# A change to a kernel

A Trainium2 kernel in Tile. Each change is traced through the code before it is run; then its result is given, and at the end why.

## The inputs

From the reference program:

~~~python
D_MODEL = 1024
BATCH = 1
SEQ = 512
DEPTH = 2
GRID_W = 64
CTX_LEN = 256
RET_HEADS = 4
RET_DK = 64
RET_DV = 128
RET_CHUNK = 128
RET_QK_W = RET_HEADS * RET_DK
RET_V_W = RET_HEADS * RET_DV
NA_HEADS = 8
NA_DH = 64
NA_KH = 8
NA_KW = 16
NA_W = NA_HEADS * NA_DH
MLA_HEADS = 8
MLA_Q_RANK = 256
MLA_KV_RANK = 256
MLA_NOPE = 64
MLA_ROPE = 32
MLA_DV = 64
MLA_V_W = MLA_HEADS * MLA_DV
D_FF = 4 * D_MODEL
ROPE_BASE = 10000.0
Q_BLOCK = 128
EPS = 1e-5
DEEPNORM_ALPHA = (2 * DEPTH) ** 0.25
DEEPNORM_BETA = (8 * DEPTH) ** -0.25
IN_SPLITS = (RET_QK_W, RET_QK_W, RET_V_W, RET_V_W, RET_V_W, NA_W, NA_W, NA_W,
             MLA_Q_RANK, MLA_KV_RANK, MLA_ROPE, D_MODEL, D_MODEL, D_MODEL)
IN_WIDTH = sum(IN_SPLITS)
kernel_name = 'hybrid_retention_natten_mla_dit_block'
_drawn_inputs = setup_inputs
def setup_inputs(seed: int = 0) -> dict:
    key = jax.random.key(seed)
    ks = jax.random.split(key, 24)
    f32 = jnp.float32
    L = DEPTH
    D = D_MODEL
    def nrm(k, shape, s):
        return s * jax.random.normal(k, shape, f32)
    base_decay = -(5.0 + jnp.arange(RET_HEADS, dtype=f32)) * float(np.log(2.0))
    return {
        'x': nrm(ks[0], (BATCH, SEQ, D), 1.0),
        'c': nrm(ks[1], (BATCH, D), 1.0),
        'ctx': nrm(ks[2], (BATCH, CTX_LEN, D), 1.0),
        'c_ctx': nrm(ks[3], (D,), 1.0),
        'w_ada': nrm(ks[4], (L, D, 6 * D), 0.5 * D ** -0.5),
        'b_ada': nrm(ks[5], (L, 6 * D), 0.01),
        'w_in': nrm(ks[6], (L, D, IN_WIDTH), D ** -0.5),
        'ret_log_decay': base_decay + nrm(ks[7], (L, 2, RET_HEADS), 0.1),
        'ret_gn_gain': 1.0 + nrm(ks[8], (L, RET_V_W), 0.02),
        'na_rpb': nrm(ks[9], (L, NA_HEADS, 2 * NA_KH - 1, 2 * NA_KW - 1), 0.1),
        'mla_q_norm': 1.0 + nrm(ks[10], (L, MLA_Q_RANK), 0.02),
        'mla_w_qup': nrm(ks[11], (L, MLA_Q_RANK, MLA_HEADS * (MLA_NOPE + MLA_ROPE)), MLA_Q_RANK ** -0.5),
        'mla_kv_norm': 1.0 + nrm(ks[12], (L, MLA_KV_RANK), 0.02),
        'mla_w_kvup': nrm(ks[13], (L, MLA_KV_RANK, MLA_HEADS * (MLA_NOPE + MLA_DV)), MLA_KV_RANK ** -0.5),
        'w_branch_ret': nrm(ks[14], (L, RET_V_W, D), DEEPNORM_BETA * RET_V_W ** -0.5),
        'w_branch_na': nrm(ks[15], (L, NA_W, D), DEEPNORM_BETA * NA_W ** -0.5),
        'w_branch_mla': nrm(ks[16], (L, MLA_V_W, D), DEEPNORM_BETA * MLA_V_W ** -0.5),
        'w_out': nrm(ks[17], (L, D, D), DEEPNORM_BETA * D ** -0.5),
        'w_ff1': nrm(ks[18], (L, D, D_FF), D ** -0.5),
        'w_ff2': nrm(ks[19], (L, D_FF, D), DEEPNORM_BETA * D_FF ** -0.5),
        'ln_gain': 1.0 + nrm(ks[20], (L, 2, D), 0.02),
        'ln_bias': nrm(ks[21], (L, 2, D), 0.01),
    }
def setup_inputs(seed=0):
    import zlib
    import numpy as np
    out = dict(_drawn_inputs(seed))
    spreads = {}
    factors = {'ctx': 5.032,
     'c_ctx': 4.182,
     'b_ada': 6.997,
     'ret_log_decay': 26.352,
     'ret_gn_gain': 8.0,
     'na_rpb': 64.0,
     'mla_q_norm': 8.0,
     'mla_w_qup': 8.0,
     'mla_kv_norm': 8.0,
     'mla_w_kvup': 5.608,
     'w_branch_na': 5.199,
     'w_branch_mla': 5.796,
     'ln_bias': 2.685}
    for name, (base, spread) in spreads.items():
        noise = np.random.default_rng([zlib.crc32(name.encode()), seed]).standard_normal(out[name].shape)
        drawn = base * np.exp(spread * noise) if base else spread * noise
        out[name] = jnp.asarray(drawn.astype(out[name].dtype))
    for name, factor in factors.items():
        out[name] = (out[name] * factor).astype(out[name].dtype)
    return out
~~~

## The kernel

This version passes the check below. Parts that the changes do not touch are left out, as marked.

~~~python
import math
from contextlib import ExitStack
import concourse.bass as bass
import concourse.tile as tile
from concourse import mybir
# ... lines 6 to 11 stand in the diff
PSUM = bass.MemoryType.PSUM
DEPTH = 2
D = 1024
KT = D // 128
NX = 512
NZ = 256
GW = 64
EPS = 1e-5
ALPHA = (2 * DEPTH) ** 0.25
# ... lines 21 to 27 stand in the diff
WANT = ((4.0, 2.0, 4.0), (4.0, 2.0, 4.0))
class Units:
    def __init__(self):
        self.index = {}
        self.blocks = []
    def add(self, key, block):
        self.index[key] = len(self.blocks)
        self.blocks.append(block)
OFF = {}
_o = 0
for _n, _w in (("rq", 256), ("rk", 256), ("rv", 512), ("gf", 512), ("gb", 512), ("nq", 512), ("nk", 512),
# ... lines 39 to 41 left out
def unit_index():
    keys = []
    for l in range(DEPTH):
        keys += [(l, "ada", c) for c in range(48)]
        for n, c in (("rq", 2), ("rk", 2), ("nq", 4), ("nk", 4), ("pq", 2), ("pkv", 2), ("pkr", 1),
# ... lines 47 to 57 left out
    return {k: i for i, k in enumerate(keys)}
def pack_weights(inp):
    import numpy as np
    idx = unit_index()
    out = np.zeros((len(idx), 128, 1024), np.float32)
    def fm(w):
        k = w.shape[0] // 128
        return w.reshape(k, 128, w.shape[1]).transpose(1, 0, 2).reshape(128, -1)
    swap = np.concatenate([np.arange(16, 32), np.arange(16)])
    for l in range(DEPTH):
        wi, wa = inp["w_in"][l], inp["w_ada"][l]
# ... lines 69 to 75 stand in the diff
                put((n, i), fm(wi[:, s : s + 128]))
        kr = wi[:, OFF["pkr"] : OFF["pkr"] + 32]
        put(("pkr", 0), fm(np.concatenate([kr, kr[:, swap], kr, kr[:, swap]], axis=1)))
        for n in ("rv", "gf", "gb", "nv"):
            for i in range(2):
                s = OFF[n] + 256 * i
                for j in range(2):
                    put((n, i, j), fm(wi[512 * j : 512 * j + 512, s : s + 256]))
        q = inp["mla_w_qup"][l].reshape(256, 8, 96)
        q = np.concatenate([q, q[:, :, 64:][:, :, swap]], axis=2)
        for i in range(2):
            put(("qup", i), q[:, 4 * i : 4 * i + 4].reshape(2, 128, 4, 128).transpose(1, 2, 0, 3).reshape(128, -1))
        kv = inp["mla_w_kvup"][l].reshape(256, 8, 128)
        kn = kv[:, :, :64].reshape(256, 512)
        put(("kup", 0), kn.reshape(2, 128, 4, 128).transpose(1, 2, 0, 3).reshape(128, -1))
        for i in range(2):
            put(("vup", i), fm(kv[:, 4 * i : 4 * i + 4, 64:].reshape(256, 256)))
        for b, n in enumerate(("w_branch_ret", "w_branch_na", "w_branch_mla")):
            w = inp[n][l]
            for i in range(4):
                put(("br", b, i), w[:, 256 * i : 256 * i + 256].reshape(4, 128, 2, 128).transpose(1, 2, 0, 3).reshape(128, -1))
        for i in range(8):
            put(("out", i), fm(inp["w_out"][l][:, 128 * i : 128 * i + 128]))
        for j in range(8):
            for i in range(4):
                s = 512 * j + 128 * i
                put(("ff1", j, i), fm(inp["w_ff1"][l][:, s : s + 128]))
                w = inp["w_ff2"][l][512 * j : 512 * j + 512, 256 * i : 256 * i + 256]
                put(("ff2", j, i), w.reshape(4, 128, 2, 128).transpose(1, 2, 0, 3).reshape(128, -1))
    return out
SP_BADA, SP_GN, SP_QN, SP_KN, SP_LNG, SP_LNB, SP_LD = 0, 48, 52, 54, 56, 72, 88
SP_N = 96
def pack_small(inp):
    import numpy as np
    out = np.zeros((DEPTH, 128, SP_N), np.float32)
    def col(v):
        return v.reshape(-1, 128).T
    for l in range(DEPTH):
        out[l, :, SP_BADA : SP_BADA + 48] = col(inp["b_ada"][l])
        out[l, :, SP_GN : SP_GN + 4] = col(inp["ret_gn_gain"][l])
        out[l, :, SP_QN : SP_QN + 2] = col(inp["mla_q_norm"][l])
        out[l, :, SP_KN : SP_KN + 2] = col(inp["mla_kv_norm"][l])
        out[l, :, SP_LNG : SP_LNG + 16] = col(inp["ln_gain"][l].reshape(-1))
        out[l, :, SP_LNB : SP_LNB + 16] = col(inp["ln_bias"][l].reshape(-1))
        out[l, :, SP_LD : SP_LD + 8] = inp["ret_log_decay"][l].reshape(1, 8)
    return out
NA_START = (0, 8, 24, 32)
def pack_bias(rpb):
    import numpy as np
    out = np.full((DEPTH, 8, 2, 128, 2, 256), NEG, np.float32)
    for b in range(4):
        qc, qr = np.divmod(np.arange(128), 8)
        kc, kr = np.divmod(np.arange(256), 8)
        qcol, kcol = 16 * b + qc, NA_START[b] + kc
        start = np.clip(qcol - 8, 0, GW - 16)
        inside = (kcol[None] >= start[:, None]) & (kcol[None] < start[:, None] + 16)
        dr = kr[None] - qr[:, None] + 7
        dc = np.clip(kcol[None] - qcol[:, None] + 15, 0, 30)
        out[:, :, b // 2, :, b % 2, :] = np.where(inside, rpb[:, :, dr, dc], np.float32(NEG))
    return out.reshape(DEPTH, 8, 2, 128, 512)
TAB_N = 9
def tables():
    import numpy as np
    def ang(rot):
        t = np.arange(NX)
        n = rot // 4
        inv = (np.float32(10000.0) ** (-2.0 * np.arange(n, dtype=np.float32) / np.float32(rot // 2))).astype(np.float32)
        row, col = (t // GW).astype(np.float32), (t % GW).astype(np.float32)
        a = np.concatenate([row[:, None] * inv, col[:, None] * inv], axis=-1).astype(np.float32)
        return np.cos(a).T.astype(np.float32), np.sin(a).T.astype(np.float32)
    tab = np.zeros((TAB_N, 128, 512), np.float32)
    c, s = ang(64)
    tab[0] = np.concatenate([c, c, c, c], axis=0)
    tab[1] = np.concatenate([-s, s, -s, s], axis=0)
    c, s = ang(32)
    cos, sin = np.concatenate([c, c], axis=0), np.concatenate([-s, s], axis=0)
    sc = np.float32(MLA_SCALE)
    tab[2, :64] = sc
    tab[2, 64:96], tab[2, 96:] = cos * sc, sin * sc
    tab[3, 64:96], tab[3, 96:] = cos, sin
    p = np.arange(128, dtype=np.float32)[:, None]
    j = np.arange(256, dtype=np.float32)[None]
    tab[4, :, :256], tab[4, :, 256:] = np.maximum(j - p, 0), np.maximum(128 + p - j, 0)
    tab[5, :, :256], tab[5, :, 256:] = j >= p, j <= 128 + p
    tab[6, :, :256], tab[6, :, 256:] = j + 1, 256 - j
    tab[7, :, :128] = np.eye(128)
    for i in range(2):
        tab[7, :, 130 + i] = (255 - (128 * i + p))[:, 0]
        tab[7, :, 132 + i] = (128 * i + p)[:, 0]
    return tab
class Fill:
    def __init__(self):
        self.urgent = []
        self.jobs = []
        self.credit = 0.0
    def step(self):
        for queue in (self.urgent, self.jobs):
            while queue:
                c = next(queue[0], None)
                if c is not None:
                    return c
                queue.pop(0)
# ... lines 178 to 186 left out
    def finish(self, gen):
        if gen in self.urgent:
            self.urgent.remove(gen)
        for _ in gen:
            pass
    def rest(self):
        while self.step() is not None:
            pass
class Pending:
    def __init__(self):
        self.queue = []
    def add(self, gen):
        self.queue.append(gen)
    def step(self):
        while self.queue:
            if next(self.queue[0], "end") != "end":
                return
            self.queue.pop(0)
    def rest(self):
        while self.queue:
            self.step()
# ... lines 208 to 214 stand in the diff
    dbls = ctx.enter_context(tc.tile_pool(name="dbls", bufs=N_DBL))
    sgls = ctx.enter_context(tc.tile_pool(name="sgls", bufs=N_SGL))
    pts_ = ctx.enter_context(tc.tile_pool(name="pts", bufs=N_PT))
    fts = ctx.enter_context(tc.tile_pool(name="fts", bufs=N_FT))
# ... lines 219 to 225 stand in the diff
    ps_t = ctx.enter_context(tc.tile_pool(name="ps_t", bufs=1, space=PSUM))
    ps_o = ctx.enter_context(tc.tile_pool(name="ps_o", bufs=1, space=PSUM))
    count = [0]
    def nm(s):
        count[0] += 1
        return f"{s}_{count[0]}"
    def dbl(s="d"):
        return dbls.tile([128, 1024], F32, tag="dbl", name=nm(s))
    def sgl(s="s"):
        return sgls.tile([128, 512], F32, tag="sgl", name=nm(s))
    def ft(s="f"):
        return fts.tile([128, 512], F32, tag="ft", name=nm(s))
    def bank_d():
        return ps_d.tile([128, 512], F32, tag="pd", name=nm("pd"))
    def bank_s():
        return ps_s.tile([128, 1024], F32, tag="pss", name=nm("pss"))
    def bank_t():
        return ps_t.tile([128, 1024], F32, tag="pst", name=nm("pst"))
    def bank_o():
        return ps_o.tile([128, 512], F32, tag="pso", name=nm("pso"))
    class Turns:
        def __init__(self, alloc):
            self.alloc, self.left = alloc, []
        def __call__(self):
# ... lines 250 to 252 left out
            return self.left.pop(0)
    def tiny(n=4):
        return small.tile([128, 8], F32, tag="tiny", bufs=12, name=nm("tiny"))[:, :n]
    def R(ap):
        return ap.bitcast(F32R)
    act, dve, pool, pe, sync = nc.scalar, nc.vector, nc.gpsimd, nc.tensor, nc.sync
    fill, pend = Fill(), Pending()
    deferred = []
    def hi_of(dst, src, scale=1.0):
# ... lines 262 to 269 stand in the diff
        sync.dma_start(t, sp[l])
        spt.append(t)
    ctab = const.tile([128, 136], F32, name="ctab")
    sync.dma_start(ctab, tab[7, :, :136])
    ident = ctab[:, :128]
    half = const.tile([128, 4], F32, name="half")
    dve.memset(half, -0.5)
    ones = const.tile([128, 1], F32, name="ones")
    dve.memset(ones, 1.0 / D)
    def load(*key):
        raw = wraw.tile([128, 1024], F32, tag="wraw", name=nm("wraw"))
        sync.dma_start(raw, wu[IDX[key]])
        return raw
    turn = [0]
    def weight(*key, own=False):
        raw = load(*key)
        if own:
            w = (dbl("w"), dbl("w"))
        else:
            t = wsp.tile([128, 2, 1024], F32, tag="wsp", name=nm("wsp"))
            w = (t[:, 0], t[:, 1])
        hi_of(w[0], raw)
        turn[0] ^= 1
        lo_of(w[1], raw, w[0], pool if turn[0] else dve)
        return w
    def weight_part(key, off, n):
        raw = sgl("wpr")[:, :n]
        sync.dma_start(raw, wu[IDX[key]][:, off : off + n])
        w = (dbl if n > 256 else sgl)("wp").rearrange("p (t n) -> p t n", t=2)
        w = (w[:, 0, :n], w[:, 1, :n])
        hi_of(w[0], raw)
        lo_of(w[1], raw, w[0])
        return w
    def mm3(ps, a, b, start, stop):
        pe.matmul(ps, R(a[0]), R(b[0]), start=start, stop=False)
        pe.matmul(ps, R(a[0]), R(b[1]), start=False, stop=False)
        pe.matmul(ps, R(a[1]), R(b[0]), start=False, stop=stop)
    def cut(pair, cols):
        return (pair[0][:, cols], pair[1][:, cols])
    def fm(ps, w, off, h, ks, nk):
        for k in ks:
            o = off + 128 * k
            mm3(ps, cut(w, slice(o, o + 128)), h[k], k == 0, k == nk - 1)
    def fm_groups(w, off, groups, nk):
        r = []
        for h, n in groups:
            p = bank_d()[:, :n]
# ... lines 317 to 360 stand in the diff
        return [t[:, i * n : (i + 1) * n] for i in range(t.shape[-1] // n)]
    def new_operand(n, nk):
        if n == 512:
            return [tuple(halves(dbl("op"), 512)) for _ in range(nk)]
        if nk == 1:
            return [tuple(halves(sgl("op"), 256))]
        r = []
        for _ in range(nk // 2):
            a = halves(dbl("op"), 256)
            r += [(a[0], a[1]), (a[2], a[3])]
        return r
    def new_tiles(n, nk):
        r = []
        while len(r) < nk:
            r += halves(dbl("t"), n)
        return r[:nk]
# ... lines 377 to 379 left out
    def affine_split(pair, src, scale, shift, eng):
        t = sgl("mh")[:, : src.shape[-1]]
        dve.tensor_scalar(t, src, scale, shift, op0=ALU.mult, op1=ALU.add)
        act.activation(R(pair[0]), src, AF.Identity, scale=scale, bias=shift)
        lo_of(pair[1], t, pair[0], eng)
    def transposed(src, nkt, ps):
# ... lines 386 to 388 left out
        t = pts_.tile([128, 1536], F32, tag="pt", name=nm("pt"))[:, : 256 * nkt].rearrange("p (k q) -> p k q", q=256)
# ... lines 390 to 394 left out
    def soft(p, src, nmax, scale):
        s = tiny(2)
        act.activation(p, src, AF.Exp, bias=nmax, scale=scale, accum_out=s[:, 0:1])
        dve.reciprocal(s[:, 1:2], s[:, 0:1])
        dve.tensor_scalar(p, p, s[:, 1:2], 0.0, op0=ALU.mult, op1=ALU.add)
# ... lines 400 to 420 left out
    def token_major(ps, lhs, ws, nk_unit, nk):
        for k in range(nk):
# ... lines 423 to 427 left out
            pe.matmul(ps, R(a[0]), R(w[1][:, o : o + 256]), start=False, stop=k == nk - 1)
# ... lines 429 to 432 left out
    def plain_item(get, pst, finish):
# ... lines 434 to 444 left out
        def s1():
            st["pt"] = transposed(st["p"], 4, pst())
        def s2():
            o = bank_o()
            for i in range(2):
                weighted(o[:, 256 * i : 256 * i + 256], st["v"], st["pt"][2 * i : 2 * i + 2])
# ... lines 451 to 454 left out
    def pipeline(items, lags, want):
        n = len(items)
        for t in range(n + lags[-1]):
            due = deferred[:]
            del deferred[:]
            for s, lag in enumerate(lags):
                if 0 <= t - lag < n:
                    items[t - lag][s]()
                fill.feed(want / len(lags))
            for d in due:
                d()
        while deferred:
            deferred.pop(0)()
    def token_sums(cols):
        ps = bank_o()
        for terms, c in cols:
            for i, t in enumerate(terms):
# ... lines 472 to 476 left out
    class Normed:
        def __init__(self, l, gain, n, banks):
            self.g = [spt[l][:, gain + i : gain + i + 1] for i in range(2)]
            self.n = n
            self.raw = [sgl("pr")[:, :n] for _ in range(2)]
            self.sq = [sgl("sq")[:, :n] for _ in range(2)]
            for i in range(2):
                act.activation(self.raw[i], banks[i], AF.Copy)
                act.activation(self.sq[i], banks[i], AF.Square)
        def sums(self):
# ... lines 487 to 489 left out
            dve.tensor_scalar(self.rs, ss[:, :nt], D / 256.0, EPS, op0=ALU.mult, op1=ALU.add)
            pool.tensor_tensor(self.rs, self.rs, half[:, 0:1].broadcast_to([128, nt]), op=ALU.pow)
        def result(self):
            ps = bank_d()[:, : self.n]
            spread(ps, 0, self.rs, self.n)
            o = new_operand(self.n, 2)
            for i in range(2):
                dve.scalar_tensor_tensor(self.raw[i], self.raw[i], self.g[i], ps, ALU.mult, ALU.mult)
                split_into(o[i], self.raw[i])
            return o
    def mla(l, hx, hz, need, qn, kn, res, want, ahead):
        qtab, ktab = sgl("qtab"), sgl("ktab")
        sync.dma_start(qtab, tab[2])
        sync.dma_start(ktab, tab[3])
        ys = [[dram.tile([128, n], F32, name=f"my{l}_{i}_{n}") for i in range(4)] for n in ((NX, NZ) if need else (NX,))]
        res.extend(ys)
        krd = [[dram.tile([32, n], F32, name=f"kr{l}_{i}_{n}") for i in range(2)] for n in (NX, NZ)]
        lhss = tok_tiles(kn[0], NX) + tok_tiles(kn[1], NZ)
        state = {}
        def prep_rope():
            krx, krz = new_operand(NX, 1)[0], new_operand(NZ, 1)[0]
            w = weight(l, "pkr", 0)
            ps, pz = fm_groups(w, 0, [(hx, NX), (hz, NZ)], KT)
            t = sgl("kr")
            dve.tensor_tensor(t[64:128], ps[64:128], ktab[64:128], op=ALU.mult)
# ... lines 515 to 524 left out
        def prep_values(hg):
            vup = weight_part((l, "vup", hg), 0, 512)
            vs = new_tiles(512, 6)
            for i0 in range(0, 6, 2):
                ps = bank_d()
# ... lines 530 to 534 left out
        def prep_keys(pair):
            kup = weight_part((l, "kup", 0), 256 * pair, 256)
            kx2 = [new_operand(NX, 1)[0] for _ in range(2)]
# ... lines 538 to 550 left out
            yield cost(6 * 768)
        def prep_query(head):
            qup = weight_part((l, "qup", head // 4), 256 * (head % 4), 256)
            pq = fm_groups(qup, 0, [(qn[0], NX)] + ([(qn[1], NZ)] if need else []), 2)
            qx, qz = new_operand(NX, 1)[0], None
            t = sgl("q")
            dve.tensor_tensor(t, pq[0], qtab, op=ALU.mult)
# ... lines 558 to 562 left out
            if need:
                qz = new_operand(NZ, 1)[0]
                t = sgl("qz")[:, :NZ]
                act.activation(t[0:96], pq[1][0:96], AF.Copy, scale=MLA_SCALE)
# ... lines 567 to 569 left out
            yield cost(6 * (768 if need else 512))
# ... lines 571 to 573 left out
        jobs = {}
        def begin(head):
            for g in jobs.pop(head):
                fill.finish(g)
        def queue_next(head):
# ... lines 579 to 581 left out
            jobs[head + 1] = ([prep_keys((head + 1) // 2)] if head % 2 else []) + [prep_query(head + 1)]
            fill.urgent.extend(jobs[head + 1])
# ... lines 584 to 636 left out
        jobs[0] = [prep_keys(0), prep_query(0)]
# ... lines 638 to 653 left out
    class Natten:
# ... lines 655 to 717 left out
        def x_item(self, pair, o, b, ahead):
# ... lines 719 to 724 left out
            def s0():
# ... lines 726 to 732 left out
                qx, _ = state["nq", pair]
# ... lines 734 to 795 left out
    def ret_gates(l, hx, hz, need, store):
        tiles = (tok_tiles(hx, NX) + tok_tiles(hz, NZ))[: 6 if need else 4]
        for p2 in range(2):
            for i in range(len(tiles)):
                store[p2, i] = [dram.tile([128, 256], F32, name=f"gd{l}_{p2}_{i}_{dr}") for dr in range(2)]
        for p2 in range(2):
            for dr, name in enumerate(("gf", "gb")):
                wg = [weight(l, name, p2, j) for j in range(2)]
                for i, lhs in enumerate(tiles):
# ... lines 805 to 808 left out
                    dve.scalar_tensor_tensor(g, g, 1.0, p, ALU.add, ALU.mult)
                    act.dma_start(store[p2, i][dr], g)
                    yield cost(24 * 256)
    class Retention:
        def __init__(self, l, hx, hz, need, gates, res):
            self.l, self.hx, self.hz, self.need, self.gates = l, hx, hz, need, gates
            self.ys = [[dram.tile([128, n], F32, name=f"ry{l}_{i}_{n}") for i in range(4)]
                       for n in ((NX, NZ) if need else (NX,))]
            res.extend(self.ys)
            S = spt[l]
            e, u, d, r = tiny(8), tiny(8), tiny(8), tiny(8)
            lg = self.lg = const.tile([128, 8], F32, name=f"lg{l}")
            act.activation(e, S[:, SP_LD : SP_LD + 8], AF.Exp)
            dve.tensor_scalar(u, e, -1.0, 1.0, op0=ALU.mult, op1=ALU.add)
            dve.tensor_scalar(d, u, -1.0, 1.0, op0=ALU.mult, op1=ALU.add)
# ... lines 824 to 826 left out
            dve.tensor_tensor(r, r, e, op=ALU.mult)
            dve.tensor_tensor(u, u, r, op=ALU.mult)
            dve.tensor_scalar(d, d, 0.0, -1.0, op0=ALU.is_equal, op1=ALU.mult)
            dve.tensor_tensor(d, d, e, op=ALU.mult)
            dve.tensor_tensor(lg, u, d, op=ALU.add)
            kd = self.kd = const.tile([128, 2, 4, 2], F32, name=f"kd{l}")
            cd = self.cd = const.tile([128, 4], F32, name=f"cd{l}")
            for i in range(2):
                for dr in range(2):
                    dve.tensor_scalar(kd[:, i, :, dr], lg[:, 4 * dr : 4 * dr + 4], ctab[:, 130 + 2 * dr + i : 131 + 2 * dr + i], 0.0, op0=ALU.mult, op1=ALU.add)
            act.activation(kd, kd, AF.Exp)
            for dr in range(2):
                rows = slice(64 * dr, 64 * dr + 64)
                act.activation(cd[rows], lg[rows, 4 * dr : 4 * dr + 4], AF.Exp, scale=256.0)
            self.state = {}
            self.bank = Turns(bank_s)
        def prep(self, p2):
            l, need, lg = self.l, self.need, self.lg
            hx, hz = self.hx, self.hz
            tiles = tok_tiles(hx, NX) + tok_tiles(hz, NZ)
            cs = dbl("rot")
            cos, sin = cs[:, :512], cs[:, 512:]
            sync.dma_start(cos, tab[0])
            sync.dma_start(sin, tab[1])
            def rotated(name, scale, zneed):
                w = weight(l, name, p2)
                ps = fm_groups(w, 0, [(hx, NX)] + ([(hz, NZ)] if zneed else []), KT)
                a, b = sgl("ra"), sgl("rb")
                act.activation(a, ps[0], AF.Copy, scale=scale)
# ... lines 856 to 858 left out
                dve.tensor_tensor(a, a, cos, op=ALU.mult)
                pool.tensor_tensor(b, b, sin, op=ALU.mult)
# ... lines 861 to 864 left out
                if zneed:
                    az = sgl("rz")[:, :NZ]
                    act.activation(az, ps[1], AF.Copy, scale=scale)
# ... lines 868 to 871 left out
            yield cost(24 * 768)
            qx, qz, q32, _ = rotated("rq", 1.0, need)
            yield cost(24 * (768 if need else 512))
            wv = [weight(l, "rv", p2, j) for j in range(2)]
            vs = new_tiles(512, 6)
            for i in range(0, 6, 2):
                ps = bank_d()
                for j in range(2):
                    p = ps[:, 256 * j : 256 * j + 256]
                    token_major(p, tiles[i + j], wv, 4, KT)
                    v_tile(vs[i + j], p, 128)
                yield cost(48 * 256)
            kt = new_tiles(512, 6)
            for src, i0 in ((k32, 0), (kz32, 4)):
                nt = src.shape[-1] // 128
                ps = bank_d()
                for i in range(nt):
                    pe.transpose(ps[:, 128 * i : 128 * i + 128], src[:, 128 * i : 128 * i + 128], ident)
                for i in range(nt):
# ... lines 891 to 894 left out
                    dve.tensor_tensor(f.rearrange("p (h t d) -> p h t d", h=2, t=2), v, dk, op=ALU.mult)
                    hi_of(t[:, :256], f)
                    lo_of(t[:, 256:], f, t[:, :256], pool)
                yield cost(512)
            dm, qp = dbl("dist"), sgl("qpos")
            dist, mask = dm[:, :512], dm[:, 512:]
            for t, i in ((dist, 4), (mask, 5), (qp, 6)):
                sync.dma_start(t, tab[i])
            gm = new_tiles(512, 2)
            for o in range(2):
                for dr in range(2):
                    c = 4 * dr + 2 * p2 + o
                    act.activation(gm[o][:, 256 * dr : 256 * dr + 256], dist[:, 256 * dr : 256 * dr + 256], AF.Exp, scale=lg[:, c : c + 1])
                pool.tensor_tensor(gm[o], gm[o], mask, op=ALU.mult)
            qd = sgl("qd")
            for o in range(2):
                for dr in range(2):
                    rows = slice(64 * o, 64 * o + 64)
                    c = 4 * dr + 2 * p2 + o
                    act.activation(qd[rows, 256 * dr : 256 * dr + 256], qp[rows, 256 * dr : 256 * dr + 256], AF.Exp, scale=lg[rows, c : c + 1])
            kvt = new_tiles(256, 3)
            kvs = []
            for c in range(3):
                ps = bank_d()
# ... lines 919 to 929 left out
                kvs.append(s)
                yield cost(8 * 256)
            for o in range(2):
                h = 2 * p2 + o
                for dr in range(2):
                    rows = slice(64 * dr, 64 * dr + 64)
                    dve.scalar_tensor_tensor(kvs[dr][rows, o], kvs[2][rows, o], self.cd[rows, h : h + 1], kvs[dr][rows, o], ALU.mult, ALU.add)
# ... lines 937 to 946 left out
            for o in range(2):
                t = sgl("qc")
                rows = slice(64 * o, 64 * o + 64)
                for dr in range(2):
                    dk = qd[rows, 256 * dr : 256 * dr + 256].unsqueeze(1).broadcast_to([64, 2, 256])
                    dve.tensor_tensor(t[64 * dr : 64 * dr + 64].rearrange("p (c n) -> p c n", c=2), q32[rows].rearrange("p (c n) -> p c n", c=2), dk, op=ALU.mult)
                x = new_operand(NX, 1)[0]
                split_into(x, t, pool)
                qc.append(x)
            self.state[p2] = (qx, qz, kx, kz, vs, gm, st1, st2, qc)
        def item(self, p2, o, c):
# ... lines 958 to 961 left out
            def s0():
# ... lines 963 to 965 left out
                for ct in range(2):
                    for dr in range(2):
                        sync.dma_start(gt[:, ct, dr], self.gates[p2, 2 * c + ct][dr][:, 128 * o : 128 * o + 128])
                sc = self.bank()
# ... lines 970 to 973 left out
                t, u = dbl("pf")[:, :768], dbl("pf")[:, :768]
                for d, parts in ((0, ((0, 0, 256), (384, 0, 128))), (384, ((256, 256, 256), (0, 384, 128)))):
                    f = sgl("pf")[:, :384]
                    e = 0
                    for a, b, n in parts:
                        dve.tensor_tensor(f[:, e : e + n], sc[:, a : a + n], gm[o][:, b : b + n], op=ALU.mult)
# ... lines 980 to 982 left out
            def s1():
# ... lines 984 to 986 left out
                for ct in range(2):
                    for dr in range(2):
# ... lines 989 to 1000 left out
                        for n, (a, b) in enumerate(mms):
# ... lines 1002 to 1006 left out
                mv = small.tile([128, 4, 2], F32, tag="mv", name=nm("mv"))
                st6 = small.tile([128, 4, 6], F32, tag="st6", name=nm("st6"))
                rs = small.tile([128, 4], F32, tag="rs", name=nm("rs"))
# ... lines 1010 to 1014 left out
                for i in range(4):
                    v = ov[:, i // 2, i % 2]
                    dve.tensor_scalar(v, v, mv[:, i, 0:1], rs[:, i : i + 1], op0=ALU.subtract, op1=ALU.mult)
                pool.tensor_tensor(ov, ov, st["gt"], op=ALU.mult)
                pool.tensor_tensor(ov[:, :, 0], ov[:, :, 0], ov[:, :, 1], op=ALU.add)
            def s2():
                ov = st["ov"]
                ps = bank_o()[:, :256]
                for ct in range(2):
                    pe.transpose(ps[:, 128 * ct : 128 * ct + 128], ov[:, ct, 0], ident)
                if c == 0:
                    self.state["y"] = [sgl("ry")[:, :n] for n in ((NX, NZ) if self.need else (NX,))]
                y = self.state["y"]
                dst = y[0][:, c0 : c0 + 256] if c < 2 else y[1]
                dve.tensor_scalar(dst, ps, spt[self.l][:, SP_GN + h : SP_GN + h + 1], 0.5, op0=ALU.mult, op1=ALU.mult)
                if c == (2 if self.need else 1):
                    for g in range(len(self.ys)):
                        deferred.append(lambda g=g: act.dma_start(self.ys[g][h], y[g]))
# ... lines 1033 to 1039 stand in the diff
        for b in (2, 1, 0):
            for f in range(KT):
                w = weight(l, f"g{b}", f)
                for g, (h, n) in enumerate(groups):
                    ps = bank_d()[:, :n]
                    fm(ps, w, 0, h, range(KT), KT)
# ... lines 1046 to 1056 stand in the diff
                t = sgl("yb")[:, :n]
                sync.dma_start(t, y[g][k])
                split_into(ops[g][k], t)
        fresh = not total
        if fresh:
            total.extend(new_tiles(n, KT) for n in sizes)
        tiles = [(f, g, n) for f in range(KT) for g, n in enumerate(sizes)]
        def fetch(f, g, n):
            t = ft("gl")[:, :n]
            act.dma_start(t, gates[b, f][g])
            return t
        ahead = fetch(*tiles[0])
        for i, (f, g, n) in enumerate(tiles):
            if f % 2 == 0 and g == 0:
                w = weight(l, "br", b, f // 2)
            t = ahead
            if i + 1 < len(tiles):
                ahead = fetch(*tiles[i + 1])
            ps = bank_d()[:, :n]
            fm(ps, w, 512 * (f % 2), ops[g], range(4), 4)
            a = total[g][f]
            if fresh:
                dve.scalar_tensor_tensor(a, t, 1.0, ps, ALU.add, ALU.mult)
            else:
                s = sgl("ms")[:, :n]
                dve.scalar_tensor_tensor(s, t, 1.0, ps, ALU.add, ALU.mult)
# ... lines 1083 to 1088 stand in the diff
            self.n = n
            self.s, self.q = sgl("lns")[:, :n], sgl("lnq")[:, :n]
            self.first = None
        def add(self, f, u):
            if f == 0:
                act.activation(self.q, u, AF.Square)
                self.first = u
                return
            t = sgl("lnt")[:, : self.n]
# ... lines 1098 to 1100 left out
    def layer_norm(l, which, tok, us, st, dst, lm, kind, ready):
        n, nt = st.n, st.n // 128
        yield
# ... lines 1104 to 1107 left out
        dve.tensor_tensor(v, m, m, op=ALU.mult)
        dve.tensor_tensor(v, ss[:, nt : 2 * nt], v, op=ALU.subtract)
        dve.tensor_scalar(v, v, 0.0, EPS / ALPHA ** 2, op0=ALU.max, op1=ALU.add)
        pool.tensor_tensor(v, v, half[:, 0:1].broadcast_to([128, nt]), op=ALU.pow)
        S = spt[l]
        c = 8 * which
        gain, shift = S[:, SP_LNG + c : SP_LNG + c + 8], S[:, SP_LNB + c : SP_LNB + c + 8]
        if dst is not None:
            sc = mods[lm][:, 8 * kind + 8 : 8 * kind + 16, tok]
            sh = mods[lm][:, 8 * kind : 8 * kind + 8, tok]
            gain2, shift2 = tiny(8), tiny(8)
            dve.tensor_tensor(gain2, gain, sc, op=ALU.mult)
            dve.tensor_tensor(shift2, shift, sc, op=ALU.mult)
            dve.tensor_tensor(shift2, shift2, sh, op=ALU.add)
        yield
        ps = bank_s()
# ... lines 1124 to 1127 left out
        for f in range(KT):
            u = us[f]
            dve.tensor_tensor(u, u, mean, op=ALU.subtract)
            dve.tensor_tensor(u, u, rstd, op=ALU.mult)
            if dst is not None:
                affine_split(dst[f], u, gain2[:, f : f + 1], shift2[:, f : f + 1], pool)
            act.activation(u, u, AF.Identity, scale=gain[:, f : f + 1], bias=shift[:, f : f + 1])
            ready(f)
            if f % 2:
                yield
# ... lines 1138 to 1140 left out
    def outer(banks, ws, h, k):
        for ps, w in zip(banks, ws):
            fm(ps, w, 0, h, [k], KT)
    def normed_all(specs, want):
        ns = [Normed(*s) for s in specs]
        for x in ns:
            x.sums()
        fill.feed(want)
        r = []
        for x in ns:
            r.append(x.result())
        return r
    xd = [dram.tile([128, NX], F32, name=f"xd{f}") for f in range(KT)]
# ... lines 1154 to 1159 stand in the diff
        for k in range(KT):
# ... lines 1161 to 1167 stand in the diff
            affine_split(hx[k], t, mod(0, 1, k, 0), mod(0, 0, k, 0), dve)
            affine_split(hz[k], u, mod(0, 1, k, 1), mod(0, 0, k, 1), pool)
            if k == 0:
                ws = first_weights(0, 4)
            else:
                outer(bx, ws, hx, k - 1)
                outer(bz, ws, hz, k - 1)
        outer(bx, ws, hx, KT - 1)
        outer(bz, ws, hz, KT - 1)
# ... lines 1177 to 1179 left out
    for l in range(DEPTH):
        need = l < DEPTH - 1
        want = WANT[l]
        if l == 0:
            hx, hz, ws, bx, bz = opening()
            groups = [(hx, NX), (hz, NZ)]
# ... lines 1186 to 1189 left out
            fm(b3, ws[3], 0, hz, range(KT), KT)
            kn = [kx_.result(), kz_.result()]
            qx_ = Normed(0, SP_QN, NX, bx[2:])
            qx_.sums()
            qz_ = Normed(0, SP_QN, NZ, [bz[2], b3])
            qz_.sums()
        else:
            groups = [(hx, NX)]
            kn, qx_, qz_ = start
# ... lines 1199 to 1206 stand in the diff
        ret = Retention(l, hx, hz, need, g_ret, y_ret)
        mla(l, hx, hz, need, qn, kn, y_mla, want[0], na.start)
        preps = [ret.prep(0), ret.prep(1)]
        na.run(want[1], lambda: fill.urgent.append(preps[0]))
        fill.finish(preps[0])
        fill.urgent.append(preps[1])
        ret.run(0, want[2])
# ... lines 1214 to 1226 stand in the diff
            yop = yop[::-1]
            rounds = [(0, slice(0, NZ)), (1, slice(0, NX))]
        else:
            bufs = [(0, NX)]
            rounds = [(0, slice(0, 256)), (0, slice(256, 512))]
        us = [new_tiles(n, KT) for _, n in bufs]
        h2 = [new_operand(n, KT) for _, n in bufs]
        def nothing(f):
            pass
        for r, (b, cols) in enumerate(rounds):
            tok = bufs[b][0]
            n = cols.stop - cols.start
            yy = [cut(p, cols) for p in yop[b]]
            uu = [u[:, cols] for u in us[b]]
            st = Stats(n)
            def finish(f, ps):
                res = sgl("res")[:, :n]
                if l == 0:
                    sync.dma_start(res, (zT if tok else xT)[128 * f : 128 * f + 128, :])
                else:
                    sync.dma_start(res, xd[f][:, cols])
                dve.scalar_tensor_tensor(uu[f], ps, mod(l, 2, f, tok), res, ALU.mult, ALU.add)
                st.add(f, uu[f])
            f0 = 0
            if r == 0:
                early = [(weight(l, "out", f), bank_d()[:, :n]) for f in range(3)]
                for w, ps in early:
                    fm(ps, w, 0, yy, range(KT - 1), KT)
                for f, (w, ps) in enumerate(early):
                    fm(ps, w, 0, yy, [KT - 1], KT)
                    finish(f, ps)
                f0 = 3
            for f in range(f0, KT):
                w = weight(l, "out", f)
                finish(f, fm_groups(w, 0, [(yy, n)], KT)[0])
# ... lines 1262 to 1268 stand in the diff
        for j in range(8):
            apart = j in (0, 7)
            for rnd in [[r] for r in rounds] if apart else [[(b, slice(0, n)) for b, (_, n) in enumerate(bufs)]]:
                ns = [c.stop - c.start for _, c in rnd]
                hid = [new_operand(n, 4) for n in ns]
                hs = [([cut(p, c) for p in h2[b]], n) for (b, c), n in zip(rnd, ns)]
                for i in range(4):
                    w = weight(l, "ff1", j, i)
                    for g, ps in enumerate(fm_groups(w, 0, hs, KT)):
                        t = sgl("rl")[:, : ns[g]]
                        act.activation(t, ps, AF.Relu)
                        dve.tensor_tensor(t, t, t, op=ALU.mult)
                        split_into(hid[g][i], t, pool)
                    next(later, None)
# ... lines 1283 to 1285 left out
                def evacuate(g, f, ps):
                    b, c = rnd[g]
                    tok = bufs[b][0]
# ... lines 1289 to 1291 left out
                    elif j < 7:
                        dve.tensor_tensor(a, ps, a, op=ALU.add)
                        if j == 6:
                            dve.scalar_tensor_tensor(a, a, mod(l, 5, f, tok), us[b][f][:, c], ALU.mult, ALU.add)
                    else:
                        dve.scalar_tensor_tensor(a, ps, mod(l, 5, f, tok), a, ALU.mult, ALU.add)
                        stats.add(f, a)
                for i in range(4):
                    w = weight(l, "ff2", j, i)
                    if i == 0:
                        bt = bank_t() if len(rnd) == 2 else None
                        banks = []
                        for jj in range(2):
                            for g, n in enumerate(ns):
                                ps = (bank_d() if g == len(ns) - 1 else bt[:, 512 * jj : 512 * jj + 512])[:, :n]
                                fm(ps, w, 512 * jj, hid[g], range(3), 4)
                                banks.append((g, jj, ps))
                        for g, jj, ps in banks:
                            fm(ps, w, 512 * jj, hid[g], [3], 4)
                            evacuate(g, jj, ps)
                    else:
                        for jj in range(2):
                            for g, n in enumerate(ns):
                                ps = bank_d()[:, :n]
                                fm(ps, w, 512 * jj, hid[g], range(4), 4)
                                evacuate(g, 2 * i + jj, ps)
                    next(later, None)
                    pend.step()
                if j == 6:
                    for _ in later:
                        pass
                if last:
                    b, cols = rnd[0]
                    tok, n = bufs[b][0], ns[0]
                    aa = [a[:, cols] for a in acc[b]]
                    if need:
                        h_next[tok] = new_operand(n, KT)
# ... lines 1329 to 1334 left out
                    ln = layer_norm(l, 1, tok, aa, stats, h_next[tok] if need else None, l + 1, 0, ready)
                    pend.add(ln)
        if need:
# ... lines 1338 to 1340 left out
            bz = [bank_d()[:, :NZ] for _ in range(2)]
            fm(bz[0], ws[0], 0, hz, range(KT), KT)
            pend.step()
            fm(bz[1], ws[1], 0, hz, range(KT), KT)
# ... lines 1345 to 1348 left out
            bx = [bank_d(), bank_d(), bt[:, :512], bt[:, 512:]]
            for k in range(KT):
# ... lines 1351 to 1355 left out
            qx_.sums()
            start = ([kx_.result(), kz_], qx_, None)
        else:
            pend.rest()
def kernel(**inputs):
    import numpy as np
    import concourse.bacc as bacc
    from concourse.bass_utils import run_bass_kernel_spmd
    inp = {k: np.ascontiguousarray(v) for k, v in inputs.items()}
# ... lines 1365 to 1372 stand in the diff
        "tab": tables(),
    }
    nc = bacc.Bacc("TRN2", target_bir_lowering=False, num_devices=1)
# ... lines 1376 to 1381 stand in the diff
~~~

## The check

Each version is built for the chip and then run in the instruction-level simulator with its race detector on. The run must end, and the outputs must be finite and agree with the reference within bounds. A version can fail by a data race, a semaphore race, a deadlock, NaN or inf, wrong values, a read of memory that it has not written, or a refusal by the build. The simulator fills memory that was never written with NaN and refuses most reads of bytes that still belong to an earlier tile. Tile gives a tile its slot at its first write; tiles of one tag take their slots in the order in which the code first writes them, while other ready work may be reordered; a deadlock over slots is found when the kernel is built.

## Change 1, to the kernel above

~~~diff
--- before.py
+++ after.py
@@ -6,6 +6,7 @@
 from concourse._compat import with_exitstack
 F32 = mybir.dt.float32
 F32R = mybir.dt.float32r
+BF16 = mybir.dt.bfloat16
 AF = mybir.ActivationFunctionType
 ALU = mybir.AluOpType
 AX = mybir.AxisListType.X
@@ -21,7 +22,7 @@
 NEG = -1.0e30
 MLA_SCALE = 96.0 ** -0.5
 N_DBL = 30
-N_SGL = 12
+N_SGL = 11
 N_PT = 2
 N_FT = 3
 N_W = 3
@@ -69,7 +70,7 @@
         def put(key, block):
             out[idx[(l,) + key], :, : block.shape[1]] = block
         for c in range(48):
-            put(("ada", c), fm(wa[:, 128 * c : 128 * c + 128]))
+            put(("ada", c), wa[:, 128 * c : 128 * c + 128].T)
         for n, c in (("rq", 2), ("rk", 2), ("nq", 4), ("nk", 4), ("pq", 2), ("pkv", 2), ("g0", 8), ("g1", 8), ("g2", 8)):
             for i in range(c):
                 s = OFF[n] + 128 * i
@@ -208,7 +209,7 @@
 def cost(columns):
     return columns / 2400.0
 @with_exitstack
-def block_kernel(ctx, tc, xT, zT, cT, wu, sp, bias, tab, out):
+def block_kernel(ctx, tc, xT, zT, cond, wu, sp, bias, tab, out):
     nc = tc.nc
     IDX = unit_index()
     const = ctx.enter_context(tc.tile_pool(name="const", bufs=1))
@@ -219,7 +220,7 @@
     wraw = ctx.enter_context(tc.tile_pool(name="wraw", bufs=2))
     graw = ctx.enter_context(tc.tile_pool(name="graw", bufs=2))
     wsp = ctx.enter_context(tc.tile_pool(name="wsp", bufs=N_W))
-    small = ctx.enter_context(tc.tile_pool(name="small", bufs=8))
+    small = ctx.enter_context(tc.tile_pool(name="small", bufs=4))
     dram = ctx.enter_context(tc.tile_pool(name="dram", bufs=1, space=bass.MemoryType.DRAM))
     ps_d = ctx.enter_context(tc.tile_pool(name="ps_d", bufs=3, space=PSUM))
     ps_s = ctx.enter_context(tc.tile_pool(name="ps_s", bufs=1, space=PSUM))
@@ -262,8 +263,6 @@
         act.activation(R(dst), src, AF.Copy, scale=scale)
     def lo_of(dst, src, hi, eng=None):
         (eng or dve).tensor_tensor(R(dst), src, hi, op=ALU.subtract)
-    craw = const.tile([128, 2, KT], F32, name="craw")
-    sync.dma_start(craw, cT)
     spt = []
     for l in range(DEPTH):
         t = const.tile([128, SP_N], F32, name=f"sp{l}")
@@ -317,44 +316,37 @@
             fm(p, w, off, h, range(nk), nk)
             r.append(p)
         return r
-    cst = const.tile([128, KT, 2], F32, name="cst")
-    cth = const.tile([128, 2, KT], F32, name="cth")
-    act.activation(cth, craw, AF.Tanh, scale=0.5)
-    dve.scalar_tensor_tensor(cth, cth, 1.0, craw, ALU.add, ALU.mult)
-    for i in range(2):
-        dve.tensor_scalar(cst[:, :, i], cth[:, i, :], 0.5, 0.0, op0=ALU.mult, op1=ALU.add)
     mods = [const.tile([128, 48, 2], F32, name=f"mod{l}") for l in range(DEPTH)]
-    MOD_SCALE = (None, None, 0.5 / ALPHA, None, None, 1.0 / ALPHA)
-    def modulation(l, c, raws, bank):
-        ps = bank()[:, :2]
-        nk = KT // len(raws)
-        for k in range(KT):
-            o = 128 * (k % nk)
-            pe.matmul(ps, raws[k // nk][:, o : o + 128], cst[:, k, :], start=k == 0, stop=k == KT - 1)
+    MOD_ADJUST = ((0, 1), (1, 1), (0, 0.5 / ALPHA), (0, 1), (1, 1), (0, 1.0 / ALPHA))
+    def conditioning():
+        ts = [pts_.tile([128, 1536], F32, tag="pt", name=nm("cond")) for _ in range(2)]
+        for i, t in enumerate(ts):
+            c = t[:, :D]
+            sync.dma_start(c, cond[i : i + 1, :].partition_broadcast(128))
+            h = dbl("cth")
+            act.activation(h, c, AF.Tanh, scale=0.5)
+            dve.scalar_tensor_tensor(c, h, 1.0, c, ALU.add, ALU.mult)
+        return [t[:, :D] for t in ts] + [ts[0][:, D:].bitcast(BF16)]
+    def modulation(l, c, raw, cs):
+        for t in range(2):
+            dve.tensor_tensor_reduce(cs[2], raw, cs[t], 0.5, spt[l][:, SP_BADA + c : SP_BADA + c + 1], ALU.mult, ALU.add, mods[l][:, c, t : t + 1])
         m = mods[l][:, c, :]
-        b = spt[l][:, SP_BADA + c : SP_BADA + c + 1]
-        kind = c // 8
-        if MOD_SCALE[kind]:
-            dve.tensor_scalar(m, ps, b, MOD_SCALE[kind], op0=ALU.add, op1=ALU.mult)
-        else:
-            dve.tensor_scalar(m, ps, b, 1.0 if kind in (1, 4) else 0.0, op0=ALU.add, op1=ALU.add)
-    def modulations(l, chunks, bank):
-        def fetch(c):
-            raws = []
-            for i in range(2):
-                t = graw.tile([128, 512], F32, tag="graw", name=nm("graw"))
-                act.dma_start(t, wu[IDX[l, "ada", c]][:, 512 * i : 512 * i + 512])
-                raws.append(t)
-            return raws
-        chunks = list(chunks)
-        raws = fetch(chunks[0])
+        add, mul = MOD_ADJUST[c // 8]
+        if (add, mul) != (0, 1):
+            dve.tensor_scalar(m, m, float(add), float(mul), op0=ALU.add, op1=ALU.mult)
+    def modulations(units, cs):
+        def fetch(u):
+            t = graw.tile([128, 1024], F32, tag="graw", name=nm("graw"))
+            act.dma_start(t, wu[IDX[u[0], "ada", u[1]]])
+            return t
+        units = list(units)
+        raws = [fetch(u) for u in units[:2]]
         yield
-        for i, c in enumerate(chunks):
-            modulation(l, c, raws, bank)
+        for i, u in enumerate(units):
+            if 1 <= i < len(units) - 1:
+                raws.append(fetch(units[i + 1]))
+            modulation(*u, raws.pop(0), cs)
             yield
-            if i + 1 < len(chunks):
-                raws = fetch(chunks[i + 1])
-                yield
     def mod(l, kind, f, tok):
         return mods[l][:, 8 * kind + f, tok : tok + 1]
     def halves(t, n):
@@ -1033,7 +1025,7 @@
             return s0, s1, s2
         def run(self, p2, want):
             pipeline([self.item(p2, o, c) for o in range(2) for c in range(3 if self.need else 2)], (0, 1, 2), want)
-    def gate_tiles(l, groups, store, extra):
+    def gate_tiles(l, groups, store):
         for b in range(3):
             for f in range(KT):
                 store[b, f] = [dram.tile([128, n], F32, name=f"gg{l}_{b}_{f}_{n}") for _, n in groups]
@@ -1046,11 +1038,8 @@
                     t = ft("gate")[:, :n]
                     act.activation(t, ps, AF.Tanh, scale=0.5)
                     act.dma_start(store[b, f][g], t)
-                    next(extra, None)
                     yield cost(24 * n)
-        for _ in extra:
-            pass
-    def branch(l, b, sizes, y, gates, total, final):
+    def branch(l, b, sizes, y, gates, total, final, later):
         ops = [new_operand(n, 4) for n in sizes]
         for g, n in enumerate(sizes):
             for k in range(4):
@@ -1083,6 +1072,8 @@
                 (dve if final else pool).tensor_tensor(a, a, s, op=ALU.add)
                 if final:
                     split_into(final[g][f], a, pool)
+            if g == 0:
+                next(later, None)
             yield cost(12 * n)
     class Stats:
         def __init__(self, n):
@@ -1154,6 +1145,7 @@
     def opening():
         hx, hz = new_operand(NX, KT), new_operand(NZ, KT)
         ws = []
+        cs = conditioning()
         bt, bs = bank_t(), bank_s()
         bx = [bank_d(), bank_d(), bt[:, :512], bt[:, 512:]]
         bz = [bs[:, :256], bs[:, 512:768], bank_d()[:, :256]]
@@ -1161,7 +1153,7 @@
             for kind in (1, 0):
                 raw = dbl("ada")
                 sync.dma_start(raw, wu[IDX[0, "ada", 8 * kind + k]])
-                modulation(0, 8 * kind + k, [raw], bank_o)
+                modulation(0, 8 * kind + k, raw, cs)
             t, u = sgl("x0"), sgl("z0")[:, :NZ]
             sync.dma_start(t, xT[128 * k : 128 * k + 128, :])
             sync.dma_start(u, zT[128 * k : 128 * k + 128, :])
@@ -1199,8 +1191,7 @@
         g_ret, g_mix = {}, {}
         y_ret, y_na, y_mla = [], [], []
         fill.jobs.append(ret_gates(l, hx, hz, need, g_ret))
-        extra = modulations(0, range(16, 48), bank_d) if l == 0 else iter(())
-        fill.jobs.append(gate_tiles(l, groups, g_mix, extra))
+        fill.jobs.append(gate_tiles(l, groups, g_mix))
         fill.feed(want[0])
         qn = [qx_.result()] + ([qz_.result()] if need else [])
         na = Natten(l, hx, hz, need, y_na)
@@ -1214,13 +1205,16 @@
         fill.finish(preps[1])
         fill.rest()
         sizes = [n for _, n in groups]
+        later = iter(())
+        if l == 0:
+            later = modulations([(0, c) for c in range(16, 48)] + [(1, c) for c in range(48)], conditioning())
         total = []
-        fill.jobs.append(branch(l, 2, sizes, y_mla, g_mix, total, None))
-        fill.jobs.append(branch(l, 1, sizes, y_na, g_mix, total, None))
+        fill.jobs.append(branch(l, 2, sizes, y_mla, g_mix, total, None, later))
+        fill.jobs.append(branch(l, 1, sizes, y_na, g_mix, total, None, later))
         ret.run(1, want[2])
         fill.rest()
         yop = [new_operand(n, KT) for n in sizes]
-        for _ in branch(l, 0, sizes, y_ret, g_mix, total, yop):
+        for _ in branch(l, 0, sizes, y_ret, g_mix, total, yop, later):
             pass
         if need:
             bufs = [(1, NZ), (0, NX)]
@@ -1262,7 +1256,6 @@
                 pend.step()
             pend.add(layer_norm(l, 0, tok, uu, st, [cut(p, cols) for p in h2[b]], l, 3, nothing))
         acc = [new_tiles(n, KT) for _, n in bufs]
-        later = modulations(l + 1, range(48), bank_o) if need else iter(())
         if need:
             hx, hz = None, None
             h_next = [None, None]
@@ -1365,8 +1358,7 @@
     arrays = {
         "xT": np.ascontiguousarray(inp["x"][0].T),
         "zT": np.ascontiguousarray(inp["ctx"][0].T),
-        "cT": np.ascontiguousarray(
-            np.stack([inp["c"][0].reshape(KT, 128).T, inp["c_ctx"].reshape(KT, 128).T], axis=1)),
+        "cond": np.stack([inp["c"][0], inp["c_ctx"]]),
         "wu": pack_weights(inp),
         "sp": pack_small(inp),
         "bias": pack_bias(inp["na_rpb"]),
@@ -1376,6 +1368,6 @@
     aps = {k: nc.dram_tensor(k, v.shape, mybir.dt.from_np(v.dtype), kind="ExternalInput").ap() for k, v in arrays.items()}
     o = nc.dram_tensor("outT", (D, NX), F32, kind="ExternalOutput").ap()
     with tile.TileContext(nc) as tc:
-        block_kernel(tc, aps["xT"], aps["zT"], aps["cT"], aps["wu"], aps["sp"], aps["bias"], aps["tab"], o)
+        block_kernel(tc, aps["xT"], aps["zT"], aps["cond"], aps["wu"], aps["sp"], aps["bias"], aps["tab"], o)
     r = run_bass_kernel_spmd(nc, [arrays], core_ids=[0])
     return np.ascontiguousarray(r.results[0]["outT"].T)[None]
~~~

### Trace

1. The hunks, in the diff's order.
 - `BF16` is added as a dtype name.
 - `N_SGL` goes from 12 to 11: one 2 KiB slot less in tag "sgl".
 - The "ada" blocks in `wu` become `wa[:, 128c:128c+128].T`: output feature on partitions, the 1024 inputs along the free dimension.
 - The kernel argument `cT` becomes `cond`; pool `small` goes from 8 to 4 bufs.
 - `craw`, `cst` and `cth` are removed with their DMA.
 - `conditioning()` is new: two "pt" tiles, two "dbl" tiles, and a bf16 view of the first pt tile's tail.
 - `modulation` moves from TensorE and a PSUM bank to `dve.tensor_tensor_reduce` into `mods[l][:, c, t]`. `modulations` takes (layer, chunk) units and [128, 1024] "graw" tiles.
 - `gate_tiles` loses `extra`; `branch` gains `later` and does `next(later, None)` when `g == 0`.
 - `opening` calls `conditioning()`; `later` is now made once in layer 0, for chunks 16..47 of layer 0 and 0..47 of layer 1.
 - The old `later` before the feed-forward is removed; the host packs `cond` as [2, 1024].

2. Value of one modulation. `conditioning` puts (tanh(c/2)+1)·c in each row copy, the same row on all 128 partitions. The reduce multiplies by `raw`, scales by 0.5 and starts from the bias, so it gives w·silu(c)+b. `MOD_ADJUST` then gives +1 for kinds 1 and 4, 0.5/ALPHA for kind 2 and 1/ALPHA for kind 5, as before. Element k of `raw`'s row is `wa[k, 128c+p]`, and `cond` is in natural order. The values agree.

3. Operands of the reduce. `cs[2]` is `ts[0][:, D:].bitcast(BF16)`: 512 fp32 columns become 1024 bf16 elements, matching `raw`. Only the elementwise product goes there; the sum goes to fp32 `mods`. All operands are in SBUF from partition 0, so the quadrant hazard does not arise. Whether the builder takes a pointer as the start value, a bf16 product, or a [1, 1024] row through `partition_broadcast` is not shown; the Trainium skill does not say. Some refusal risk remains.

4. Space, bytes per partition. dbl 30·4096 = 122880; sgl 11·2048 = 22528; pt 2·6144 = 12288; ft 3·2048 = 6144; wraw 2·4096 = 8192; graw 2·4096 = 8192; wsp 3·8192 = 24576. The sum is 204800. The visible small and const tiles add about 3.5 KB, to roughly 208300. The Trainium skill's SBUF page gives about 208 KiB usable, 212992. Against the passing version the growth is 4096 − 2048 − 640 (mv, st6, rs) − 192, about 1.2 KB. The visible total fits; unseen tags keep this from being exact.

5. Does `graw` run short with two bufs? Before the first yield units 0 and 1 are fetched. At i = 0 nothing is fetched and unit 0 is consumed. At i = 1 unit 2 is fetched into unit 0's slot, whose readers come earlier. At i = 40, unit 41 takes unit 39's slot. At i = 78, unit 79 is fetched; at i = 79 none. No cycle.

6. The pt slots. The opening's two are last read at k = 7, before `transposed` needs any. The second pair is written after `mla` and `na.run`, and is held at the latest until `for _ in later` drains at j = 6. In between run `ret.run(1)`, the branches, the output projection and the feed-forward; their printed lines use dbl, sgl and ft, not pt. Layer 1's `transposed` comes after the drain. `cth` is read by one following DVE instruction each, so it holds a dbl slot briefly.

7. sgl with 11 slots. During MLA `qtab` stays live, plus context queries, plus "wpr" and "wp" together. The exact peak depends on left-out lines, so a slot cycle is possible but not shown.

8. Who writes each `mods` column before its first read? The opening covers kinds 1 and 0 of layer 0, chunks 0..15. Chunks 16..47 depend on how far `later` is driven. Each `branch` loops over 8 values of f and steps `later` once per f, under `if g == 0`. Three branches give 24 steps by the time branch 0 ends.

9. Those 24 steps by hand. Step 1 enters the generator, fetches units 0 and 1, and stops at the bare `yield` after `raws = [...]`; no modulation. Step 2 writes unit 0, chunk 16. Step 13 writes unit 11, chunk 27. Step 24 writes unit 22, chunk 38. Chunk 39, unit 23, needs a 25th step.

10. Is chunk 39 read before that? `finish` uses `mod(l, 2, f, tok)`, chunks 16..23: written. After round 0, `pend.add(layer_norm(l, 0, ..., l, 3, nothing))` queues a norm with kind 3. Its first `pend.step()` stops at the opening `yield`; the second runs on to `sc = mods[lm][:, 8 * kind + 8 : 8 * kind + 16, tok]`, chunks 32..39, and to `dve.tensor_tensor(gain2, gain, sc, op=ALU.mult)`. Round 1 has f = 0..7 with a `pend.step()` each, so this read is traced at f = 1.

11. Is there another step of `later` before it? Between branch 0 and round 1 the printed code has the `bufs`, `us` and `h2` setup, the out projection and `pend.step()`; none touches `later`. The next ones are `next(later, None)` inside `for j in range(8)`, after both rounds. The removed code drained with `for _ in extra: pass` at the end of `gate_tiles`, so all 48 chunks were written by then; the new code has no drain at this point. Tile orders by traced accesses, so the later write of chunk 39 is placed after this read and cannot supply it.

12. What lies there? `mods[0]` is a const tile with its own slot, and only columns 0..38 have been written. Column 39 is never-written memory, which the simulator fills with NaN. It goes into column 7 of `gain2` and `shift2`, and through `affine_split` into `h2[.][7]`, which every ff1 group contracts over.

13. The remaining reads: kind 5, chunks 40..47, is first used at j = 6, after many steps and the drain. Layer 1's chunks are complete by the same drain. Those close.

14. Ranking. The read of chunk 39 by the first layer norm of layer 0, one step short, is in program order and happens on every schedule. A build refusal of the new reduce or broadcast, or an sgl slot cycle, would come earlier but is only possible. The forecast is a read of never-written bytes of `mods[0]`, which would otherwise show as NaN.

Verdict before the run: it reads memory that it has not written, or goes out of bounds (chance of passing: 4 in 100).

### Result

The version read memory that it had not written, or went out of bounds.

~~~text
RuntimeError: Attempt to read data for sbuf tensor mod0_106 (id: 11) accessed memory that's partially uninitialized
~~~

## Trying a fix

Steps 9 to 12 found this. The message's mod0_106 is `mods[0]`, and "partially uninitialized" fits `sc` over chunks 32..39 with only chunk 39 missing. The 24 branch steps must write 24 units, so the generator's fetch-only first step has to come beforehand.

~~~diff
--- before.py
+++ after.py
@@ -1209,4 +1209,5 @@
         if l == 0:
             later = modulations([(0, c) for c in range(16, 48)] + [(1, c) for c in range(48)], conditioning())
+            next(later)
         total = []
         fill.jobs.append(branch(l, 2, sizes, y_mla, g_mix, total, None, later))
~~~

The added step takes only the two graw fetches, so branch step 24 writes unit 23, chunk 39, before the norm. The 56 remaining units match the 16 + 5·8 feed-forward steps before j = 6, ahead of kind 5. No tile or slot is added. What remains is a hidden fault: the simulator stopped early, so the sums beside a bf16 product and later overlaps are untested. Chance of passing: 84 in 100.

The patched version passed the check.

The pass confirms the count in the simulator; the patched version was not run on a chip. The patch cures the fault and gives up no part of the change, though no branch step is spare.

The cause says "must write 24 units" and that the fetch-only step "has to come beforehand". Neither is forced: one added step between branch 0 and f = 1 of round 1 would write chunk 39 as well.

## Why change 1 failed

The rule comes from the code and the message: Tile orders conflicting accesses as they are traced, so a write traced later cannot feed an earlier read. In the original kernel `for _ in extra: pass` at the end of `gate_tiles` completed chunks 16..47 before the branches. On a chip (not run) the column would hold whatever SBUF held, so `h2[0][7]` would be wrong.

The trace in hindsight. Steps 8 to 11 decided it, and their counts hold.

Step 12 is false in "into `h2[.][7]`": only `h2[0]`, the context tokens, is hit. The image norm's read is traced after the feed-forward's first `next(later, None)`, which is step 25 in the failing version.

Step 13 is false in "after many steps and the drain": kind 5 is read inside `evacuate` at j = 6, before that drain. Its last chunk, 47, is written by step 33 in the failing version, during j = 0, so the conclusion stands.

The patched version keeps the reduce, the row broadcast, `N_SGL = 11` and the pools. Its pass settles the refusal doubt of step 3, the space sum of step 4 and the slot doubt of step 7, which rested on left-out lines, for the build.

To carry over. When a producer generator is moved from a loop that drained it to one that steps it a fixed number of times, count the steps, including any that only fetch, against the highest index read before the next step.
